# A change to a kernel

A Trainium2 kernel in Tile. Each change is traced through the code before it is run; then its result is given, and at the end why.

## The inputs

From the reference program:

~~~python
D_MODEL = 1024
BATCH = 1
SEQ = 256
DEPTH = 2
GRID_W = 64
CTX_LEN = 256
HEAD_DIM = 64
RET_HEADS = 4
RET_DK = 64
RET_DV = 128
RET_CHUNK = 128
NA_HEADS = 8
NA_ROWS = 8
NA_COLS = 16
GQA_Q_HEADS = 8
GQA_KV_HEADS = 2
GQA_GROUP = GQA_Q_HEADS // GQA_KV_HEADS
Q_BLOCK = 128
D_FF = 4 * D_MODEL
ROPE_BASE = 10000.0
NORM_EPS = 1e-6
NEG_INF = -1e30
RET_QK_W = RET_HEADS * RET_DK
RET_V_W = RET_HEADS * RET_DV
NA_W = NA_HEADS * HEAD_DIM
GQA_Q_W = GQA_Q_HEADS * HEAD_DIM
GQA_KV_W = GQA_KV_HEADS * HEAD_DIM
SPLIT_SIZES = (RET_QK_W, RET_QK_W, RET_V_W, RET_V_W, NA_W, NA_W, NA_W,
               GQA_Q_W, GQA_KV_W, GQA_KV_W, D_MODEL, D_MODEL, D_MODEL)
SPLIT_POINTS = tuple(int(v) for v in np.cumsum(SPLIT_SIZES)[:-1])
IN_W = int(sum(SPLIT_SIZES))
kernel_name = "hybrid_retention_natten_gqa_dit_block"
_drawn_inputs = setup_inputs
def setup_inputs(seed: int = 0) -> dict:
    key = jax.random.key(seed)
    ks = jax.random.split(key, 24)
    f32 = jnp.float32
    d = D_MODEL
    def nrm(k, shape, scale):
        return jax.random.normal(k, shape, f32) * scale
    decay_base = jnp.log(2.0 ** (5.0 + jnp.arange(RET_HEADS, dtype=f32)) - 1.0)
    return {
        "x": nrm(ks[0], (BATCH, SEQ, d), 1.0),
        "c": nrm(ks[1], (BATCH, d), 1.0),
        "ctx": nrm(ks[2], (BATCH, CTX_LEN, d), 1.0),
        "c_ctx": nrm(ks[3], (d,), 1.0),
        "w_mod": nrm(ks[4], (DEPTH, d, 6 * d), 0.5 * d ** -0.5),
        "b_mod": nrm(ks[5], (DEPTH, 6 * d), 0.02),
        "g_pre_mix": 1.0 + nrm(ks[6], (DEPTH, d), 0.1),
        "g_post_mix": 1.0 + nrm(ks[7], (DEPTH, d), 0.1),
        "g_pre_mlp": 1.0 + nrm(ks[8], (DEPTH, d), 0.1),
        "g_post_mlp": 1.0 + nrm(ks[9], (DEPTH, d), 0.1),
        "w_in": nrm(ks[10], (DEPTH, d, IN_W), d ** -0.5),
        "ret_decay_logit": decay_base + nrm(ks[11], (DEPTH, 2, RET_HEADS), 0.1),
        "na_rel_bias": nrm(ks[12], (DEPTH, NA_HEADS, 2 * NA_ROWS - 1, 2 * NA_COLS - 1), 0.1),
        "gqa_q_norm": 1.0 + nrm(ks[13], (DEPTH, HEAD_DIM), 0.1),
        "gqa_k_norm": 1.0 + nrm(ks[14], (DEPTH, HEAD_DIM), 0.1),
        "w_br_ret": nrm(ks[15], (DEPTH, RET_V_W, d), RET_V_W ** -0.5),
        "w_br_na": nrm(ks[16], (DEPTH, NA_W, d), NA_W ** -0.5),
        "w_br_gqa": nrm(ks[17], (DEPTH, GQA_Q_W, d), GQA_Q_W ** -0.5),
        "w_out": nrm(ks[18], (DEPTH, d, d), d ** -0.5),
        "w_mlp_in": nrm(ks[19], (DEPTH, d, D_FF), d ** -0.5),
        "w_mlp_out": nrm(ks[20], (DEPTH, D_FF, d), D_FF ** -0.5),
    }
def setup_inputs(seed=0):
    import zlib
    import numpy as np
    out = dict(_drawn_inputs(seed))
    spreads = {}
    factors = {'na_rel_bias': 8.0, 'gqa_q_norm': 8.0, 'gqa_k_norm': 8.0}
    for name, (base, spread) in spreads.items():
        noise = np.random.default_rng([zlib.crc32(name.encode()), seed]).standard_normal(out[name].shape)
        drawn = base * np.exp(spread * noise) if base else spread * noise
        out[name] = __import__('jax').numpy.asarray(drawn.astype(out[name].dtype))
    for name, factor in factors.items():
        out[name] = (out[name] * factor).astype(out[name].dtype)
    return out
~~~

## The kernel

This version passes the check below. Parts that the changes do not touch are left out, as marked.

~~~python
from contextlib import ExitStack
import numpy as np
import concourse.bass as bass
import concourse.tile as tile
from concourse import mybir
from concourse._compat import with_exitstack
F32 = mybir.dt.float32
F32R = mybir.dt.float32r
I32 = mybir.dt.int32
AF = mybir.ActivationFunctionType
ALU = mybir.AluOpType
AX = mybir.AxisListType
PSUM = bass.MemoryType.PSUM
D = 1024
KC = 8
IN_W = 6912
DFF = 4096
EPS = 1e-6
RQ, RK, RV, RG, NQ, NK, NV, GQ, GK, GA, GB, GC = (
    0, 256, 512, 1024, 1536, 2048, 2560, 3072, 3584, 3840, 4864, 5888)
MANUAL = False
NS = 31
M0A = -28
M0B = -2
MLA = 16
# ... lines 26 to 32 stand in the diff
WSP = 2
NSPL = 7
PB1 = 1
TAIL2 = True
SWAP = (0, 1)
PEO = ((99, 99), (99, 99))
HLD = 2
GAPF = 0
MPE = False
M1A, M1B = 8, 40
# ... lines 43 to 55 stand in the diff
        self.tc, self.engine, self.own = tc, engine, False
    def __getattr__(self, name):
        call = getattr(self.engine, name)
        def go(*a, **k):
            ins = call(*a, **k)
            if Ordered.on or self.own:
                self.tc.keep_in_program_order(ins)
            return ins
        return go
@with_exitstack
def kernel_body(
    ctx: ExitStack,
    tc: tile.TileContext,
    x: bass.AP,
    xc: bass.AP,
    ccol: bass.AP,
    w_mod: bass.AP,
    b_mod: bass.AP,
# ... lines 74 to 77 left out
    relb: bass.AP,
# ... lines 79 to 90 left out
):
    nc = tc.nc
    v_, s_, t_ = Ordered(tc, nc.vector), Ordered(tc, nc.scalar), Ordered(tc, nc.tensor)
    const = ctx.enter_context(tc.tile_pool(name="const", bufs=1))
# ... lines 95 to 98 left out
    wrp = ctx.enter_context(tc.tile_pool(name="wrp", bufs=WR))
    whp = ctx.enter_context(tc.tile_pool(name="whp", bufs=WH))
    wlp = ctx.enter_context(tc.tile_pool(name="wlp", bufs=WH))
# ... lines 102 to 104 left out
    st = {}
    def S(name, dt=F32R):
        return sp.tile([128, 2, 512], dt, tag="s", name=name)
    def HL(name, n=512):
        if n == 512:
            t = S(name)
            return t[:, 0, :], t[:, 1, :]
        t = st.pop(("half", name), None)
        o = 512
        if t is None:
            t = st["half", name] = S(name)
# ... lines 116 to 118 left out
    def T(name, w=512):
        return tp.tile([128, w], F32, tag="t", name=name)
# ... lines 121 to 124 left out
    def att(name="pa"):
        return atp.tile([128, 512], F32, tag="at", name=name)
    def f(ap):
        return ap.bitcast(F32)
    def ts(o, i, s1, s2, o0, o1):
        v_.tensor_scalar(out=o, in0=i, scalar1=s1, scalar2=s2, op0=o0, op1=o1)
    def tt(o, a, b, op):
        return v_.tensor_tensor(out=o, in0=a, in1=b, op=op)
    def stt(o, a, s, b, o0, o1):
        v_.scalar_tensor_tensor(out=o, in0=a, scalar=s, in1=b, op0=o0, op1=o1)
    def split(src, hi, lo, scale=None):
        if scale is None:
            s_.copy(hi, src)
            tt(lo, src, f(hi), ALU.subtract)
        else:
            s_.activation(hi, src, AF.Copy, scale=scale)
            stt(lo, src, scale, f(hi), ALU.mult, ALU.subtract)
    def rsqrt(y, v, a):
        ts(y.bitcast(I32), v.bitcast(I32), -0.5, 1597463007.0, ALU.mult, ALU.add)
        for _ in range(3):
            stt(a, y, -0.5, v, ALU.mult, ALU.mult)
            tt(a, a, y, ALU.mult)
            stt(y, a, 1.5, y, ALU.add, ALU.mult)
    def mm3(ps, a, b, first, last):
        (ah, al), (bh, bl) = a, b
        t_.matmul(ps, ah, bh, start=first, stop=False)
        t_.matmul(ps, ah, bl, start=False, stop=False)
        t_.matmul(ps, al, bh, start=False, stop=last)
    def mm3_pair(outs, keeps, moves):
        for p, (i, j) in enumerate(((0, 0), (0, 1), (1, 0))):
            for o, a, b in zip(outs, keeps, moves):
                t_.matmul(o, a[i], b[j], start=(p == 0), stop=(p == 2))
    ident = const.tile([128, 128], F32, tag="ident", name="ident")
    cosT = const.tile([128, 256], F32, tag="cosT", name="cosT")
    sinT = const.tile([128, 256], F32, tag="sinT", name="sinT")
    rel = const.tile([128, 2, 256], F32, tag="rel", name="rel")
    sel = const.tile([128, 20], F32, tag="sel", name="sel")
# ... lines 162 to 167 stand in the diff
    onesf = const.tile([128, 128], F32, tag="onesf", name="onesf")
    gp = const.tile([128, 4, 8], F32, tag="gp", name="gp")
    gq_gain = const.tile([128, 4], F32, tag="gain", name="gain")
    lgt = const.tile([128, 16], F32, tag="lgt", name="lgt")
    lgn = const.tile([128, 16], F32, tag="lgn", name="lgn")
    lg256 = const.tile([128, 16], F32, tag="lg256", name="lg256")
    queue = []
    loaded = [0]
    pending = []
    def wload(spec):
        ap, k, n, raw_only = spec
        raw = wrp.tile([128, 1024], F32, tag="wr", name="wr")
        nc.sync.dma_start(out=raw.rearrange("p (k n) -> p k n", k=k), in_=ap)
        return raw
    def wsplit(spec, raw):
        ap, k, n, raw_only = spec
        if raw_only:
            return (raw.rearrange("p (k n) -> p k n", k=k),)
        hi = whp.tile([128, 1024], F32R, tag="wh", name="wh")
        lo = wlp.tile([128, 1024], F32R, tag="wl", name="wl")
        s_.copy(hi, raw)
        tt(lo, raw, f(hi), ALU.subtract)
        return (hi.rearrange("p (k n) -> p k n", k=k), lo.rearrange("p (k n) -> p k n", k=k))
    def wspec(w, r0, nk, c0, n, raw_only=False):
        return (w[r0:r0 + 128 * nk, c0:c0 + n].rearrange("(k p) n -> p k n", p=128), nk, n, raw_only)
# ... lines 193 to 262 stand in the diff
                    w = slice(128 * i, 128 * i + 128)
                    mm3(pr[i], (w_[0][:, k, w], w_[1][:, k, w]), hpair(kc, 512), kc == 0, kc == 7)
# ... lines 265 to 304 stand in the diff
        return [([], go)]
    def mod_pe(l, vec):
        name = ("sh1", "sc1", "gt1", "sh2", "sc2", "gt2")[vec]
        def fin(half, ps):
            r = T("r1")
            s_.copy(r[0:1, :], ps[0:1, :])
            gb = T("gb")
            nc.gpsimd.dma_start(
                out=gb, in_=gpost[l, vec // 3, half * 512:half * 512 + 512].partition_broadcast(128))
            bb = T("bb")
            nc.gpsimd.dma_start(
                out=bb, in_=b_mod[l, vec * D + half * 512:vec * D + half * 512 + 512].partition_broadcast(128))
            if half == 0:
                st[l, name, 0] = S("G0", F32)
            pg = att("pg")
            t_.matmul(pg, onesf[0:1, :], r[0:1, :], start=True, stop=True)
            tt(bb, pg, bb, ALU.add)
            tt(st[l, name, 0][:, half, :], bb, gb, ALU.mult)
        def step(half, q):
            def go(ws):
                if q == 0:
                    st["modps"] = mmt("modps")
                ps = st["modps"]
                for k in range(2):
                    kc = 2 * q + k
                    t_.matmul(ps[0:2, :], cs[:, kc, :], ws[0][:, k, :], start=(kc == 0), stop=(kc == 7))
                if q == 3:
                    fin(half, ps)
            return go
        return [([wspec(w_mod[l], 256 * q, 2, vec * D + half * 512, 512, True)], step(half, q))
                for half in range(2) for q in range(4)]
    def mod_dve(l, vec, streams):
        name = ("sh1", "sc1", "gt1", "sh2", "sc2", "gt2")[vec]
        gate = vec in (2, 5)
        M = {}
        def fin1():
            for s in streams:
                a = st.pop(("acc", s))
                M[s] = [S("ahi"), S("alo")]
                split(a, *M[s])
        def fin2():
            if gate:
                for s in streams:
                    G = S(f"G{s}", F32)
                    st[l, name, s] = G
                    for half in range(2):
                        if s == streams[0]:
                            gb = T("gb")
                            st["gb", half] = gb
                            nc.gpsimd.dma_start(
                                out=gb, in_=gpost[l, vec // 3, half * 512:half * 512 + 512].partition_broadcast(128))
                        pg = att("pg")
                        t_.matmul(pg, ones, M[s][0][:, half, :], start=True, stop=False)
                        t_.matmul(pg, ones, M[s][1][:, half, :], start=False, stop=True)
                        tt(G[:, half, :], pg, st["gb", half], ALU.mult)
                return
            ns = len(streams)
            M["r"] = []
            for half in range(2):
                ps = att("pmr")
                for s in streams:
                    for p in range(2):
                        t_.matmul(ps, oneh[:, s, :], M[s][p][:, half, :],
                                  start=(s == 0 and p == 0), stop=(s == ns - 1 and p == 1))
                r = T("r2")
                s_.copy(r[0:2, :], ps[0:2, :])
                M["r"].append(r)
        def fin3():
            o = smp.tile([128, 8, 2], F32, tag=name, name=name, bufs=2)
            st[l, name] = o
            pt = att("pm")
            for half in range(2):
                for j in range(4):
                    jj = 8 * half + 2 * j
                    t_.transpose(pt[:, jj:jj + 2], M["r"][half][0:2, 128 * j:128 * j + 128], ident[0:2, 0:2])
            pt3 = pt[:, 0:16].rearrange("p (j e) -> p j e", e=2)
            for s in streams:
                if vec in (0, 3):
                    v_.tensor_copy(o[:, :, s], pt3[:, :, s])
                else:
                    stt(o[:, :, s], pt3[:, :, s], 1.0, gp[:, 2 * l + vec // 3, :], ALU.add, ALU.mult)
# ... lines 386 to 395 stand in the diff
                    a = st["acc", s]
                    stt(a, w, cs[:, kc, s:s + 1], brow if kc == 0 else a, ALU.mult, ALU.add)
            return go
        fins = [fin1, fin2] if gate else [fin1, fin2, fin3]
        o = [([], step(kc)) for kc in range(8)]
        for g in fins:
            o += [([], lambda ws, g=g: g())] + [([], lambda ws: None)] * GAPF
        return o
    def stats(ms, n, eps, name):
        v = sm(name + "v", 4)
        y = sm(name + "y", 4)
        a = sm(name + "a", 4)
        ts(v[:, 0:n], ms[:, 0:n], eps, -0.5, ALU.add, ALU.mult)
        ts(y[:, 0:n].bitcast(I32), v[:, 0:n].bitcast(I32), -0.5, 519526879.0, ALU.mult, ALU.add)
        cols = [slice(i, i + 1) for i in range(n)]
        for _ in range(3):
            for c in cols:
                stt(a[:, c], y[:, c], y[:, c], v[:, c], ALU.mult, ALU.mult)
            for c in cols:
                stt(y[:, c], a[:, c], 1.5, y[:, c], ALU.add, ALU.mult)
        return y
    def pre_sq(s):
        X = st["X"]
        ms = sm("pms", 4)
        z = st.pop(("zx", s), None)
        for t in range(2):
            j = z[t] if z else S("xj", F32)
            s_.activation(j, X[2 * s + t], AF.Square, scale=1.0 / 32.0, accum_out=ms[:, t:t + 1])
# ... lines 424 to 434 left out
    def pre_tr(kp, s):
        pt = att("ph")
        for j in range(2):
            kc = 2 * kp + j
            for t in range(2):
                t_.transpose(pt[:, 256 * j + 128 * t:256 * j + 128 * t + 128],
                             st["xn", s][t][:, 128 * kc:128 * kc + 128], ident)
        return pt
    def pre_h(l, which, kp, s, pt, js=(0, 1), h32=None):
        sh, sc = ("sh1", "sc1") if which == 0 else ("sh2", "sc2")
        A, B = st[l, sc], st[l, sh]
        if h32 is None:
            h32 = T("h32")
        for j in js:
            kc = 2 * kp + j
            if s == 0:
                st["hT"][kc] = HL("hT", 256 if l and which else 512)
            h = st["hT"][kc]
            c = slice(256 * s, 256 * s + 256)
            i = slice(256 * j, 256 * j + 256)
            s_.activation(h32[:, i], pt[:, i], AF.Identity, scale=A[:, kc, s:s + 1], bias=B[:, kc, s:s + 1])
            v_.tensor_copy(h[0][:, c], h32[:, i])
            tt(h[1][:, c], h32[:, i], f(h[0][:, c]), ALU.subtract)
    def pre_steps(l, which, s):
        return [([], lambda ws: pre_xn(s, pre_sq(s)))] + [
            ([], lambda ws, kp=kp: pre_h(l, which, kp, s, pre_tr(kp, s))) for kp in range(4)]
    def post(l, gname, tb, z, ms, eps):
        y = stats(ms, 1, eps, "q")
        X = st["X"][tb]
        stt(X, z, y[:, 0:1], X, ALU.mult, ALU.add)
        st.setdefault(("zx", tb // 2), []).append(z)
    def load_x(ntb):
        if "X" not in st:
            st["X"] = []
        for tb in range(len(st["X"]), ntb):
            X = S("X", F32)
# ... lines 471 to 474 left out
    def mid():
        for u in st.pop("mid", ()):
            u()
    def hpair(kc, n):
        h = st["hT"][kc]
        return (h[0][:, 0:n], h[1][:, 0:n])
    def projA(l, c0, n, done):
        def go(ws):
            ps = mmt()
            for kc in range(8):
                if kc == 4:
                    mid()
                mm3(ps[:, 0:n], (ws[0][:, kc, :], ws[1][:, kc, :]), hpair(kc, n), kc == 0, kc == 7)
            done(ps)
        return ([wspec(w_in[l], 0, 8, c0, 128)], go)
    def projB(l, c0, done):
        steps = []
        def step(q):
            def go(ws):
                if q == 0:
                    st["pB"] = [mmt(f"pB{i}") for i in range(4)]
                for tb in range(4):
                    if tb == 2:
                        mid()
                    for k in range(2):
                        kc = 2 * q + k
                        h = st["hT"][kc]
                        c = slice(128 * tb, 128 * tb + 128)
                        mm3(st["pB"][tb], (h[0][:, c], h[1][:, c]), (ws[0][:, k, :], ws[1][:, k, :]), kc == 0, kc == 7)
# ... lines 504 to 506 left out
        for q in range(4):
            steps.append(([wspec(w_in[l], 256 * q, 2, c0, 512)], step(q)))
        return steps
    def rope(q):
        sh = T("rsh")
        v_.stream_shuffle(out=sh[:, 0:256], in_=q[:, 0:256], mask=[(i + 16) % 32 for i in range(32)])
        tt(q[:, 0:256], q[:, 0:256], cosT, ALU.mult)
        tt(sh[:, 0:256], sh[:, 0:256], sinT, ALU.mult)
        tt(q[:, 0:256], q[:, 0:256], sh[:, 0:256], ALU.add)
    def decay_setup(l):
        lgs = slice(8 * l, 8 * l + 8)
        for h in range(4):
            d = S("D", F32)
            d4 = d.rearrange("p a (g b) -> p a g b", g=2)
            t1, t2 = T("d1"), T("d2")
# ... lines 522 to 525 left out
            ts(t1, rl, 0.0, lf, ALU.max, ALU.mult)
            ts(t2, rl, 0.0, nb, ALU.min, ALU.mult)
            tt(t1, t1, t2, ALU.add)
            s_.activation(d4[:, :, 1, :], two(t1), AF.Exp)
            t3 = T("d3")
            s_.activation(t3, rl, AF.Exp, scale=lf, bias=lg256[:, 8 * l + h:8 * l + h + 1])
            s_.activation(d4[:, :, 0, :], rel, AF.Exp, scale=nb, bias=lg256[:, 8 * l + 4 + h:8 * l + 5 + h])
            tt(d4[:, :, 0, :], d4[:, :, 0, :], two(t3), ALU.add)
            st[l, "D", h] = d
    def ret_units(l, n):
        lat_only = n == 256
        units = []
        def s1(pair):
            def go():
                q, k = st["rq"][pair], st["rk"][pair]
                halves = (slice(0, 64), slice(64, 128))
# ... lines 542 to 551 left out
                for ks, qs, part in groups:
                    ps = [att("ra") for _ in hs]
                    w = 512 // len(ks)
                    for i, kk in enumerate(ks):
                        o = slice(w * i, w * i + w)
# ... lines 557 to 559 left out
                    for h, t in zip(hs, ps):
                        d = st[l, "D", h].rearrange("p a (g b) -> p a g b", g=2)
                        a32 = T("a32")
                        tt(a32.rearrange("p (a b) -> p a b", a=2), t.rearrange("p (a b) -> p a b", a=2), part(d), ALU.mult)
                        a = S("ahl")
                        split(a32, a[:, 0, :], a[:, 1, :])
                        st["rA", h].append(a)
            return go
        def s2(h):
            def go():
                at = st.pop(("rA", h))
                o = att("ro")
                vv = st["rv"]
                e = slice(128 * h, 128 * h + 128)
                if lat_only:
                    todo = [(i, at[i // 2], slice(256 * (i % 2), 256 * (i % 2) + 256), slice(0, 256)) for i in range(4)]
                else:
                    todo = [(2 + i, at[1 + i], slice(0, 512), slice(0, 512)) for i in range(2)]
                    todo += [(i, at[0], slice(256 * i, 256 * i + 256), slice(0, 256)) for i in range(2)]
                for z, (i, a, c, oc) in enumerate(todo):
                    mm3(o[:, oc], (vv[i][:, 0, e], vv[i][:, 1, e]), (a[:, 0, c], a[:, 1, c]), z == 0, z == 3)
                if h == 0:
                    st["ro"] = [S("ro", F32) for _ in range(2)]
                s_.copy(st["ro"][h // 2][:, h % 2, 0:n], o[:, 0:n])
            return go
        def s3():
            nb = n // 128
            pm = att("rms")
            for h in range(4):
                sq = T("rsq")
                s_.activation(sq[:, 0:n], st["ro"][h // 2][:, h % 2, 0:n], AF.Square)
                for tb in range(nb):
                    t_.matmul(pm[:, 4 * tb + h:4 * tb + h + 1], sq[:, 128 * tb:128 * tb + 128], sel[:, 0:1],
                              start=True, stop=True)
            v, y, a = sm("r4v", 16), sm("r4y", 16), sm("r4a", 16)
            w = slice(0, 4 * nb)
            v_.tensor_scalar_add(out=v[:, w], in0=pm[:, w], scalar1=EPS)
            rsqrt(y[:, w], v[:, w], a[:, w])
            pt = att("rmt")
            for tb in range(nb):
                t_.transpose(pt[0:4, 128 * tb:128 * tb + 128], y[:, 4 * tb:4 * tb + 4], ident)
            hl = S("rinv4")
            split(pt[0:4, 0:n], hl[0:4, 0, 0:n], hl[0:4, 1, 0:n])
            st["rinv4"] = hl
        def s4(h):
            def go():
                if h == 0:
                    st["yret"] = []
                pb = att("rb")
                for p in range(2):
                    t_.matmul(pb[:, 0:n], selr[:, 128 * h:128 * h + 128], st["rinv4"][0:4, p, 0:n],
                              start=(p == 0), stop=(p == 1))
                o = st["ro"][h // 2][:, h % 2, 0:n]
                tt(o, o, st["rg"][h // 2][:, h % 2, 0:n], ALU.mult)
                tt(o, o, pb[:, 0:n], ALU.mult)
                y = HL("yret", n)
                split(o, *y)
# ... lines 617 to 626 left out
    def attn_units(l, n, kind):
# ... lines 628 to 630 left out
        def scores(outs, hs, qc, kc_):
            if na:
                q, k = st["nq"][hs[0] // 2], st["nk"][hs[0] // 2]
                rows = [slice(64 * (h % 2), 64 * (h % 2) + 64) for h in hs]
                mm3_pair(outs, [(q[0][r, qc], q[1][r, qc]) for r in rows], [(k[0][r, kc_], k[1][r, kc_]) for r in rows])
            else:
                for ps, h in zip(outs, hs):
                    q, k = st["gq"][h // 2][h % 2], st["gk"][h // 4]
                    t_.matmul(ps, q[:, qc], k[:, 0, kc_], start=True, stop=False)
                    t_.matmul(ps, q[:, qc], k[:, 1, kc_], start=False, stop=True)
# ... lines 641 to 645 left out
        def s1(hs, qb):
            def latent():
                c = slice(128 * qb, 128 * qb + 128)
                pss = [att("sl") for _ in hs]
                scores(pss, hs, c, slice(0, 512))
                for h, ps in zip(hs, pss):
                    nm = sm("nm", 2)
                    if na:
                        bt = st["bt", h]
                        b0 = (2 - 2 * qb) * 64
                        m1 = sm("m1", 2)
                        v_.tensor_tensor_reduce(out=ps[:, 0:256], in0=ps[:, 0:256], in1=bt[:, b0:b0 + 256],
                                                scale=1.0, scalar=-3.0e38, op0=ALU.add, op1=ALU.max,
# ... lines 659 to 666 left out
                    p = T("P")
                    su = sm("su", 2)
                    s_.activation(p, ps, AF.Exp, scale=sc, bias=nm[:, 0:1], accum_out=su[:, 0:1])
# ... lines 670 to 672 left out
            def context():
                pss = [att("sc") for _ in hs]
                for b in range(2):
                    c = slice(256 + 128 * b, 384 + 128 * b)
                    scores([ps[:, 256 * b:256 * b + 256] for ps in pss], hs, c, slice(256, 512))
                for h, ps in zip(hs, pss):
# ... lines 679 to 681 left out
                        v_.tensor_scalar_mul(out=nm, in0=m1, scalar1=-1.0)
                    else:
                        stt(nm, m1, -1.0, st["qsc"][:, 2:4, h], ALU.mult, ALU.mult)
                    p = T("P")
                    for b in range(2):
                        c = slice(256 * b, 256 * b + 256)
                        sc = 1.0 if na else st["qsc"][:, 2 + b, h:h + 1]
                        s_.activation(p[:, c], ps[:, c], AF.Exp, scale=sc, bias=nm[:, b:b + 1], accum_out=su[:, b:b + 1])
                    v_.reciprocal(out=su, in_=su)
                    for b in range(2):
                        c = slice(256 * b, 256 * b + 256)
                        v_.tensor_scalar_mul(out=p[:, c], in0=p[:, c], scalar1=su[:, b:b + 1])
                    st.setdefault(("P", yname, h), []).append(p)
            def go():
# ... lines 696 to 702 stand in the diff
            def go():
                P = st.pop(("P", yname, h))
                PT = []
                for g in range(2 if lat_only else 3):
                    pt = att("pt")
                    for a in range(2):
                        for b in range(2):
                            if g == 0:
                                src = P[b][:, 128 * a:128 * a + 128]
                            elif lat_only:
                                src = P[b][:, 256 + 128 * a:384 + 128 * a]
                            elif a == 0:
                                src = P[b][:, 128 + 128 * g:256 + 128 * g]
                            else:
                                src = P[2][:, 256 * b + 128 * g - 128:256 * b + 128 * g]
                            t_.transpose(pt[:, 256 * a + 128 * b:256 * a + 128 * b + 128], src, ident)
                    p = S("PT")
                    split(pt, p[:, 0, :], p[:, 1, :])
# ... lines 721 to 723 left out
        def s3(h):
            def go():
                PT = st.pop(("PT", yname, h))
                o = att("po")
                if lat_only:
                    todo = [(i, PT[i // 2], slice(256 * (i % 2), 256 * (i % 2) + 256), slice(0, 256)) for i in range(4)]
                else:
                    todo = [(2 + i, PT[1 + i], slice(0, 512), slice(0, 512)) for i in range(2)]
                    todo += [(i, PT[0], slice(256 * i, 256 * i + 256), slice(0, 256)) for i in range(2)]
                for z, (i, P, c, oc) in enumerate(todo):
                    v = vsl(h, i)
                    for p in range(2):
                        t_.matmul(o[:, oc], v, P[:, p, c], start=(z == 0 and p == 0), stop=(z == 3 and p == 1))
                if h == 0:
                    st[yname] = []
                if h % 2 == 0:
                    st["y32"] = T("y32")
                y = st["y32"]
                tl = T("ylo")
                s_.copy(tl[0:64, 0:n], o[64:128, 0:n])
                tt(y[64 * (h % 2):64 * (h % 2) + 64, 0:n], o[0:64, 0:n], tl[0:64, 0:n], ALU.add)
                if h % 2:
                    yo = HL(yname, n)
                    split(y[:, 0:n], *yo)
# ... lines 748 to 758 left out
        d1, d2, d3 = ORD[l]
        for t in range(8 + max(d1, d2, d3) // 3 + 1):
# ... lines 761 to 766 left out
    def mixer(l):
# ... lines 768 to 770 left out
        def r_q(which):
            def done(ps, nn, sc):
                q = T("rqk")
                s_.activation(q[:, 0:nn], ps[:, 0:nn], AF.Copy, scale=sc)
                rope(q)
                o = HL(which, nn)
                split(q[:, 0:nn], *o)
                st.setdefault(which, []).append(o)
            return done
        def reset(ws):
            for nm_ in ("rq", "rk", "rv", "nq", "nk", "nv", "gq"):
                st.pop(nm_, None)
        steps.append(([], reset))
        def rg_done(c):
            def done(ps):
                if c == 0:
                    st["rg"] = [S("rg", F32) for _ in range(2)]
                t = T("rgt")
                s_.activation(t[:, 0:n], ps[:, 0:n], AF.Tanh, scale=0.5)
                stt(st["rg"][c // 2][:, c % 2, 0:n], t[:, 0:n], 1.0, ps[:, 0:n], ALU.add, ALU.mult)
# ... lines 791 to 798 left out
        else:
            st["qkdone"] = lambda i, ps: r_q("rk" if i // 2 else "rq")(ps, 512, 0.125 if i // 2 else 1.0)
            steps += prologue()
            steps.append(([], lambda ws: st.pop("X")))
        steps.append(([], lambda ws: decay_setup(l)))
        def v_done(which):
            def done(tb, ps):
                o = S(which)
                if which == "nv":
                    v4 = o.rearrange("p a b -> p (a b)").rearrange("p (h t e) -> p h t e", h=8, t=2)
                    split(ps.rearrange("p (h e) -> p h e", h=8), v4[:, :, 0, :], v4[:, :, 1, :])
                else:
                    split(ps, o[:, 0, :], o[:, 1, :])
# ... lines 812 to 815 left out
        def gkv(ws4):
            ss = sm("gss", 8)
            kvs = []
            for pr in range(2):
                ps = mmt("gkv")
                for t in range(2):
                    tb = 2 * pr + t
                    c = slice(128 * tb, 128 * tb + 128)
                    for kc in range(8):
                        w = ws4[2 * (kc // 4):2 * (kc // 4) + 2]
                        h = st["hT"][kc]
                        mm3(ps[:, 256 * t:256 * t + 256], (h[0][:, c], h[1][:, c]),
                            (w[0][:, kc % 4, :], w[1][:, kc % 4, :]), kc == 0, kc == 7)
                kv = T("kv")
                s_.copy(kv, ps)
                kvs.append(kv)
                k3 = kv.rearrange("p (t e) -> p t e", t=2)[:, :, 0:128]
                sq = T("ksq")
                sq3 = sq[:, 0:256].rearrange("p (t e) -> p t e", t=2)
                tt(sq3, k3, k3, ALU.mult)
                v_.tensor_reduce(out=ss[:, 4 * pr:4 * pr + 4], in_=sq[:, 0:256].rearrange("p (a e) -> p a e", e=64),
                                 axis=AX.X, op=ALU.add)
            v, y, a = sm("gkv_v", 8), sm("gkv_y", 8), sm("gkv_a", 8)
            ts(v, ss, 1.0 / 64.0, EPS, ALU.mult, ALU.add)
            rsqrt(y, v, a)
            gv = S("gv")
            pt = att("gkt")
            for tb in range(4):
                kv = kvs[tb // 2]
                o = 256 * (tb % 2)
                c = slice(128 * tb, 128 * tb + 128)
# ... lines 847 to 909 left out
        def merge_steps(b, g0, yname, i=0):
# ... lines 911 to 981 left out
        lo, hi = PEO[l]
        for i, m in enumerate(main):
            order = lo <= i < hi
# ... lines 985 to 991 left out
    def gemm_b_steps(w, r0, nk, act, tbs, done, end=False):
        steps = []
        def step(ch, qs):
            def go(ws):
                if qs[0] == 0:
                    st["pO"] = {i: mmt(f"pO{i}") for i in tbs}
                for tb in tbs:
                    c = slice(128 * tb, 128 * tb + 128)
                    for i, q in enumerate(qs):
                        for k in range(2):
                            kc = 2 * q + k
                            a = st[act][kc]
                            mm3(st["pO"][tb], (a[0][:, c], a[1][:, c]), (ws[2 * i][:, k, :], ws[2 * i + 1][:, k, :]),
                                kc == 0, kc == nk - 1)
# ... lines 1006 to 1008 left out
        for ch in range(2):
# ... lines 1010 to 1012 left out
            for g in qs:
                steps.append(([wspec(w, r0 + 256 * q, 2, 512 * ch, 512) for q in g], step(ch, g)))
        return steps
    def wout_steps(l, s):
        def done(ch, tb, ps):
            if ch == 0:
# ... lines 1019 to 1022 left out
                st["z"].append(S("z", F32))
                st["zms"].append(smp.tile([128, 4], F32, tag="zms", name="zms", bufs=6))
            z, ms = st["z"][tb], st["zms"][tb]
            j = T("zj")
            s_.activation(j, ps, AF.Square, scale=1.0 / 32.0, accum_out=ms[:, 1 + ch:2 + ch])
            tt(z[:, ch, :], ps, st[l, "gt1", tb // 2][:, ch, :], ALU.mult)
            if ch == 1:
                tt(ms[:, 0:1], ms[:, 1:2], ms[:, 2:3], ALU.add)
                post(l, "gt1", tb, z, ms, 4.0 * EPS)
        return gemm_b_steps(w_out[l], 0, 8, "yT", (2 * s, 2 * s + 1), done, END[l][s])
    def mlp_steps(l, pre):
# ... lines 1034 to 1036 left out
        def m1(q, c, streams):
            def go(ws):
# ... lines 1039 to 1043 left out
                k = slice(256 * streams[0], 256 * streams[-1] + 256)
                ps = mmt()[:, k]
                for kc in range(8):
                    h = st["hT"][kc]
                    mm3(ps, (ws[0][:, kc, :], ws[1][:, kc, :]), (h[0][:, k], h[1][:, k]), kc == 0, kc == 7)
                r = T("rl")[:, k]
                s_.activation(r, ps, AF.Relu)
                s_.activation(r, r, AF.Square)
                split(r, o[0][:, k], o[1][:, k])
            return ([wspec(w_m1[l], 0, 8, 1024 * q + 128 * c, 128)], go)
        def done(q):
            def go(ch, tb, ps):
                if q == 0 and ch == 0:
                    if tb == 0:
                        st["z"] = []
                    st["z"].append(S("z", F32))
# ... lines 1060 to 1062 left out
                else:
                    tt(z[:, ch, :], z[:, ch, :], ps, ALU.add)
                if q == 3:
# ... lines 1066 to 1068 left out
                    j = T("zj")
                    s_.activation(j, z[:, ch, :], AF.Square, scale=1.0 / 32.0, accum_out=ms[:, 1 + ch:2 + ch])
                    tt(z[:, ch, :], z[:, ch, :], st[l, "gt2", tb // 2][:, ch, :], ALU.mult)
                    if ch == 1:
                        tt(ms[:, 0:1], ms[:, 1:2], ms[:, 2:3], ALU.add)
                        post(l, "gt2", tb, z, ms, EPS)
            return go
        def last(ch, tb, ps):
            if ch == 0:
                if tb == 0:
                    st["z"], st["zms"] = [], []
                st["z"].append(S("z", F32))
                st["zms"].append(smp.tile([128, 4], F32, tag="zms", name="zms", bufs=6))
            z, ms = st["z"][tb], st["zms"][tb]
            j = T("zj")
            s_.activation(j, ps, AF.Square, scale=1.0 / 32.0, accum_out=ms[:, 1 + ch:2 + ch])
            tt(z[:, ch, :], ps, st[l, "gt2", 0][:, ch, :], ALU.mult)
            if ch == 1:
                tt(ms[:, 0:1], ms[:, 1:2], ms[:, 2:3], ALU.add)
# ... lines 1088 to 1092 left out
        def put(tb):
            X, z, y = st["X"][tb], st["z"][tb], st["y", tb]
            for a in range(2):
                stt(X[:, a, :], z[:, a, :], y[:, 0:1], X[:, a, :], ALU.mult, ALU.add)
# ... lines 1097 to 1113 left out
            if q < 3:
                steps += gemm_b_steps(w_m2[l], 1024 * q, 8, "u", (0, 1, 2, 3), done(q))
            else:
                steps += gemm_b_steps(w_m2[l], 1024 * q, 8, "u", (0, 1), done(q))
                steps += [None]
                steps += gemm_b_steps(w_m2[l], 1024 * q, 8, "u", (2, 3), done(q))
        return steps
    def setup():
        nc.sync.dma_start(out=cc, in_=ccol)
        nc.gpsimd.dma_start(out=ident, in_=ident_in)
        nc.gpsimd.dma_start(out=gp, in_=gpre)
        nc.gpsimd.dma_start(out=sel, in_=sel_in)
        v_.memset(brow, 0.0)
        th = sm("cth", 8, 2)
# ... lines 1128 to 1133 stand in the diff
        nc.gpsimd.dma_start(out=sinT, in_=sin_in)
        nc.gpsimd.dma_start(out=rel, in_=rel_in)
        nc.gpsimd.dma_start(out=gq_gain, in_=gains)
        sel4 = T("sel4")
        nc.gpsimd.dma_start(out=sel4[0:4], in_=sel4_in)
        v_.tensor_copy(selr, sel4[0:4])
        v_.memset(onesf, 1.0)
        v_.tensor_copy(ones, onesf)
        v_.tensor_copy(oneh[:, 0, :], brow[:, 0, 0:128])
        v_.tensor_copy(oneh[:, 1, :], brow[:, 0, 0:128])
        v_.tensor_copy(oneh[:, 0, 0:1], onesf[:, 0:1])
        v_.tensor_copy(oneh[:, 1, 1:2], onesf[:, 0:1])
        a, b, e, p = sm("lga", 16), sm("lgb", 16), sm("lge", 16), sm("lgp", 16)
        ts(a, lgt, -1.0, None, ALU.mult, ALU.bypass)
        tt(a, a, lgt, ALU.min)
        s_.activation(e, a, AF.Exp)
        v_.tensor_scalar_add(out=a, in0=e, scalar1=2.0)
        v_.reciprocal(out=a, in_=a)
        tt(e, e, a, ALU.mult)
        tt(b, e, e, ALU.mult)
        v_.memset(p, 2.0 / 17.0)
        for k in (15, 13, 11, 9, 7, 5, 3, 1):
            tt(p, p, b, ALU.mult)
            v_.tensor_scalar_add(out=p, in0=p, scalar1=2.0 / k)
        tt(p, p, e, ALU.mult)
        stt(lgt, lgt, 0.0, p, ALU.min, ALU.subtract)
        v_.tensor_scalar_mul(out=lgn, in0=lgt, scalar1=-1.0)
        v_.tensor_scalar_mul(out=lg256, in0=lgt, scalar1=256.0)
    def mods(*a):
        o = []
        for l, vec, streams in a:
            o += mod_dve(l, vec, streams)
        return o
    def weave_steps(main, fill):
        o, k = [], 0
        for i, m in enumerate(main):
            o.append(m)
            while k < len(fill) and (k + 1) * len(main) <= (i + 1) * len(fill):
# ... lines 1172 to 1209 left out
    specs = [s for ws, _ in steps for s in ws]
# ... lines 1211 to 1219 left out
    def cut():
        k = done_s[0]
        if k in held:
            with tc.issue_after(held[k].ins):
                ready[k] = wsplit(specs[k], raws.pop(k))
        else:
            ready[k] = wsplit(specs[k], raws.pop(k))
        done_s[0] += 1
    held = {}
    def ahead(i):
        lim = min(bars) if bars else len(specs)
        while done_l[0] < min(len(specs), i + LD):
            raws[done_l[0]] = wload(specs[done_l[0]])
            done_l[0] += 1
            if done_s[0] < min(done_l[0], i + SPL, lim):
                cut()
        while done_s[0] < min(done_l[0], i + SPL, lim):
            cut()
    def run():
        i = 0
        for ws, go in steps:
            if go is barrier:
                for k in range(HLD):
                    held[bars[0] + k] = st["xn_ins"]
                bars.pop(0)
                continue
            if ws and i == 0:
                with tc.issue_after(st["hold_sp"].ins), tc.issue_after(st["hold_act"].ins):
                    ahead(i + len(ws) - 1)
            elif ws:
                ahead(i + len(ws) - 1)
            got = ()
            for _ in ws:
                got += tuple(ready.pop(i))
# ... lines 1254 to 1260 left out
_INS = ['x', 'xc', 'ccol', 'w_mod', 'b_mod', 'gpre', 'gpost', 'w_in', 'decay', 'relb', 'gains', 'w_br', 'w_out',
        'w_m1', 'w_m2', 'ident', 'cos', 'sin', 'rel', 'sel', 'sel4']
def _constants():
# ... lines 1264 to 1274 left out
    sel = np.zeros((128, 20), np.float32)
    for h in range(4):
        sel[:, 4 * h + h] = 1.0 / 128.0
    sel[0:64, 16] = 1.0 / 64.0
    sel[64:128, 17] = 1.0 / 64.0
    sel[[0, 2, 4], 18] = 1.0
    sel[[1, 3, 4], 19] = 1.0
# ... lines 1282 to 1327 left out
~~~

## The check

Each version is built for the chip and then run in the instruction-level simulator with its race detector on. The run must end, and the outputs must be finite and agree with the reference within bounds. A version can fail by a data race, a semaphore race, a deadlock, NaN or inf, wrong values, a read of memory that it has not written, or a refusal by the build. The simulator fills memory that was never written with NaN and refuses most reads of bytes that still belong to an earlier tile. Tile gives a tile its slot at its first write; tiles of one tag take their slots in the order in which the code first writes them, while other ready work may be reordered; a deadlock over slots is found when the kernel is built. The race detector takes semaphore waits and drains, with what follows from them, as order. Queue order serves between TensorE's matmuls and transposes, except in the row-tile case below; on another engine it does not order a compute instruction's write after an earlier compute instruction's read, whatever the distance. It also counts as data races, when nothing orders them, two engines on one PSUM bank and 32-partition quadrant, reads included; two matmuls from different row tiles of one tiling mode into one bank and quadrant; and two Pool instructions in which different Q7 cores both read or both write the same 16 partitions, the cores being counted from each operand's start partition. A wait on an engine's compute instruction covers its earlier compute instructions. Most reads of SBUF or PSUM bytes last written under another tensor's name are refused, padding included.

## Change 1, to the kernel above

~~~diff
--- before.py
+++ after.py
@@ -26,7 +26,6 @@
 MLB = 2
 NT = 8
 NB2 = 5
-C1 = 0
 WR = 3
 WH = 3
 WLD = 3
@@ -43,13 +42,9 @@
 XLATE = True
 END = ((0, 0), (1, 0))
 ORD = ((0, 4, 5), (0, 4, 8))
-RW = 2
-PLD = 4
 FILL = (((0, 9), (9, 21), (21, 33)), ((0, 9), (7, 22), (22, 39)))
-PLAN = ["c4 t0 a0 c5 r0 f0 h0 c9 g0 c13",
-        "a1 t1 r1 c14 f1 h1 c18",
-        "a2 r2 c19 g1 t2 f2 h2",
-        "a3 t3 r3 c20 f3 h3 g2"]
+PLAN = "t0 a0 c0 r0 f0 d0 h0 g0 a1 r1 t1 c1 f1 d1 h1 a2 r2 t2 g1 c2 f2 d2 h2 a3 r3 t3 g2 c3 f3 d3 h3"
+GATE = 14
 class Ordered:
     on = False
     def __init__(self, tc, engine):
@@ -162,6 +157,9 @@
     selr = const.tile([4, 512], F32R, tag="selr", name="selr")
     cc = const.tile([128, 8, 2], F32, tag="cc", name="cc")
     cs = const.tile([128, 8, 2], F32, tag="cs", name="cs")
+    csz = const.tile([128, 8, 32], F32, tag="csz", name="csz")
+    selp = const.tile([128, 2], F32, tag="selp", name="selp")
+    late = const.tile([128, 1], F32, tag="late", name="late")
     brow = const.tile([128, 2, 512], F32, tag="brow", name="brow")
     ones = const.tile([128, 128], F32R, tag="ones", name="ones")
     oneh = const.tile([128, 2, 128], F32R, tag="oneh", name="oneh")
@@ -193,70 +191,64 @@
     def prologue():
         pr = []
         M = {}
-        raw, rdy = {}, {}
+        raw, hi, rdy = {}, {}, {}
         md = lambda kp: [wspec(w_mod[0], 512 * hf, 4, v * D + 256 * kp, 256) for v in range(2) for hf in range(2)]
         gm = lambda kp: [wspec(w_in[0], 256 * kp, 2, RQ, 512)]
         wts = md(0) + gm(0) + md(1) + gm(1) + md(2) + gm(2) + md(3) + gm(3)
-        mi = (0, 5, 10, 15)
-        gi = (4, 9, 14, 19)
-        def load(n):
-            while len(raw) < min(n, len(wts)):
-                i = len(raw)
-                ap, k, _, _ = wts[i]
-                t = S("pr", F32) if i % RW else wrp.tile([128, 2, 512], F32, tag="wr", name="pr")
+        flat = lambda t, k: t.rearrange("p a b -> p (a b)").rearrange("p (k n) -> p k n", k=k)
+        def load():
+            for i, (ap, k, _, _) in enumerate(wts):
+                t = wrp.tile([128, 2, 512], F32, tag="wr", name="pr") if i % 5 == 4 and i < 15 else S("pr", F32)
                 raw[i] = t
-                st["hold_sp"] = nc.sync.dma_start(
-                    out=t.rearrange("p a b -> p (a b)").rearrange("p (k n) -> p k n", k=k), in_=ap)
-        def cut(n):
-            while len(rdy) < min(n, len(wts)):
-                i = len(rdy)
-                load(i + PLD)
-                t, k = raw[i], wts[i][1]
-                hi = whp.tile([128, 2, 512], F32R, tag="wh", name="pwh") if i % 3 == 0 else S("pwh")
-                lo = wlp.tile([128, 2, 512], F32R, tag="wl", name="pwl") if i % 3 == 0 else S("pwl")
-                st["hold_act"] = s_.copy(hi, t)
-                st["hold"] = tt(lo, t, f(hi), ALU.subtract)
-                rdy[i] = [u.rearrange("p a b -> p (a b)").rearrange("p (k n) -> p k n", k=k) for u in (hi, lo)]
+                st["hold_sp"] = nc.sync.dma_start(out=flat(t, k), in_=ap)
+                if i == GATE:
+                    st["late"] = nc.gpsimd.tensor_copy(out=late, in_=t[:, 0, 0:1])
+        def cast(kp):
+            hi[kp] = whp.tile([128, 2, 512], F32R, tag="wh", name="pwh")
+            st["hold_act"] = s_.copy(hi[kp], raw[5 * kp + 4])
+        def cut(kp):
+            lo = wlp.tile([128, 2, 512], F32R, tag="wl", name="pwl")
+            st["hold"] = tt(lo, raw[5 * kp + 4], f(hi[kp]), ALU.subtract)
+            rdy[kp] = [flat(u, 2) for u in (hi[kp], lo)]
         def init():
-            msr = S("msr")
-            v_.tensor_copy(msr[:, 0, :], brow[:, 0, :])
-            v_.tensor_copy(msr[:, 1, :], brow[:, 0, :])
-            msr = msr.rearrange("p a b -> p (a b)").rearrange("p (k m) -> p k m", k=8)
-            v_.tensor_copy(msr[:, :, 0:2], cs)
-            tt(msr[:, :, 2:4], cs, f(msr[:, :, 0:2]), ALU.subtract)
-            M["msr"] = msr
+            M["bias"] = [S("bias", F32) for _ in range(2)]
+            for i, t in enumerate(M["bias"]):
+                v_.memset(t, 0.0)
+                for kp in range(2):
+                    c = 512 * i + 256 * kp
+                    nc.gpsimd.dma_start(
+                        out=t[0:2, kp, :].rearrange("o (v n) -> o v n", v=2),
+                        in_=b_mod[0, 0:2 * D].partition_broadcast(2).rearrange("o (v n) -> o v n", v=2)[:, :, c:c + 256])
+            v_.memset(selp, 0.0)
+            for j in range(4):
+                r = slice(32 * j, 32 * j + 2)
+                v_.tensor_copy(selp[r, :], ident[r, r])
             for n_ in ("sh1", "sc1"):
                 st[0, n_] = smp.tile([128, 8, 2], F32, tag=n_, name=n_, bufs=2)
             pr.extend(mmt(f"pr{i}") for i in range(4))
         def mod(kp):
-            ps = att("modps")
+            ps = M["ps", kp] = att("modps")
             for i in range(4):
                 v, hf = i // 2, i % 2
-                w = rdy[mi[kp] + i]
+                w = flat(raw[5 * kp + i], 4)
                 for k in range(4):
-                    for p in range(2):
-                        t_.matmul(ps[:, 256 * v:256 * v + 256], M["msr"][:, 4 * hf + k, :], w[p][:, k, :],
-                                  start=(hf == 0 and k == 0 and p == 0), stop=(hf == 1 and k == 3 and p == 1))
-            M["ps", kp] = ps
+                    t_.matmul(ps[32 * k:32 * k + 32, 256 * v:256 * v + 256], csz[:, 4 * hf + k, :], w[:, k, :],
+                              start=(hf == 0), stop=(hf == 1))
         def row(kp):
-            s_.copy(st["r5", kp][0:4, :], M["ps", kp][0:4, :])
-        def bias(kp):
-            r5 = st["r5", kp] = T("r5")
-            nc.gpsimd.dma_start(out=r5[4:5, :].rearrange("o (v n) -> o v n", v=2),
-                                in_=b_mod[0:1, 0:2 * D].rearrange("o (v n) -> o v n", v=2)[:, :, 256 * kp:256 * kp + 256])
+            r = M["r", kp] = T("r5")
+            tt(r, M["ps", kp], M["bias"][kp // 2][:, kp % 2, :], ALU.add)
         def fin(kp):
-            r5 = st.pop(("r5", kp))
+            r = M.pop(("r", kp))
             pt = att("pm")
             for j in range(4):
-                t_.matmul(pt[:, 2 * j:2 * j + 2], r5[0:5, 128 * j:128 * j + 128], sel[0:5, 18:20],
-                          start=True, stop=True)
+                t_.matmul(pt[:, 2 * j:2 * j + 2], r[:, 128 * j:128 * j + 128], selp, start=True, stop=True)
             p3 = pt[:, 0:8].rearrange("p (j e) -> p j e", e=2)
             hs = slice(2 * kp, 2 * kp + 2)
             v_.tensor_copy(st[0, "sh1"][:, hs, :], p3[:, 0:2, :])
             for s in range(2):
                 stt(st[0, "sc1"][:, hs, s], p3[:, 2:4, s], 1.0, gp[:, 0, hs], ALU.add, ALU.mult)
         def gemm(kp):
-            w_ = rdy[gi[kp]]
+            w_ = rdy[kp]
             for k in range(2):
                 for i in range(4):
                     kc = 2 * kp + k
@@ -265,40 +257,37 @@
         def go(ws):
             Ordered.on = True
             load_x(4)
-            load(PLD)
-            for kp in range(2):
-                bias(kp)
+            load()
             init()
             sq = [pre_sq(0)]
             pre_xn(0, sq[0])
             sq.append(pre_sq(1))
-            cut(C1)
             pre_xn(1, sq[1])
-            for kp, plan in enumerate(PLAN):
-                for c in plan.replace("_", " ").split():
-                    o, n = c[0], int(c[1:])
-                    if o == "c":
-                        cut(n)
-                    elif o == "a":
-                        mod(n)
-                    elif o == "r":
-                        row(n)
-                    elif o == "t":
-                        ph = [pre_tr(n, s) for s in range(2)]
-                    elif o == "f":
-                        fin(n)
-                        if n < 2:
-                            bias(n + 2)
-                    elif o == "h":
-                        h32 = [T("h32") for _ in range(2)]
-                        for j in range(2):
-                            for s in range(2):
-                                pre_h(0, 0, n, s, ph[s], (j,), h32[s])
-                    elif o == "g":
-                        gemm(n)
+            ph = {}
+            for c in PLAN.split():
+                o, n = c[0], int(c[1:])
+                if o == "c":
+                    cast(n)
+                elif o == "d":
+                    cut(n)
+                elif o == "a":
+                    mod(n)
+                elif o == "r":
+                    row(n)
+                elif o == "t":
+                    ph[n] = [pre_tr(n, s) for s in range(2)]
+                elif o == "f":
+                    fin(n)
+                elif o == "h":
+                    h32 = [T("h32") for _ in range(2)]
+                    for j in range(2):
+                        for s in range(2):
+                            pre_h(0, 0, n, s, ph[n][s], (j,), h32[s])
+                elif o == "g":
+                    gemm(n)
             Ordered.on = False
             gemm(3)
-            with tc.issue_after(st["hold"].ins):
+            with tc.issue_after(st["hold"].ins), tc.issue_after(st["late"].ins):
                 setup2()
             for i in range(4):
                 st["qkdone"](i, pr[i])
@@ -386,10 +375,11 @@
         def step(kc):
             def go(ws):
                 w = mrp.tile([128, 2, 512], F32, tag="mr", name="mr")
-                nc.gpsimd.dma_start(
-                    out=w, in_=w_mod[l, 128 * kc:128 * kc + 128, vec * D:vec * D + D].rearrange("p (a n) -> p a n", a=2))
-                if kc == 0:
-                    nc.gpsimd.dma_start(out=brow[0:1], in_=b_mod[l:l + 1, vec * D:vec * D + D].rearrange("o (a n) -> o a n", a=2))
+                with tc.issue_after(st["late"].ins):
+                    nc.gpsimd.dma_start(
+                        out=w, in_=w_mod[l, 128 * kc:128 * kc + 128, vec * D:vec * D + D].rearrange("p (a n) -> p a n", a=2))
+                    if kc == 0:
+                        nc.gpsimd.dma_start(out=brow[0:1], in_=b_mod[l:l + 1, vec * D:vec * D + D].rearrange("o (a n) -> o a n", a=2))
                 for s in streams:
                     if kc == 0:
                         st["acc", s] = S("acc", F32)
@@ -696,7 +686,8 @@
                 if na and qb == 0:
                     for h in hs:
                         bt = st["bt", h] = btp.tile([128, 384], F32, tag="bt", name="bt")
-                        nc.gpsimd.dma_start(out=bt, in_=relb[l, h])
+                        with tc.issue_after(st["late"].ins):
+                            nc.gpsimd.dma_start(out=bt, in_=relb[l, h])
                 context() if qb == 2 else latent()
             return go
         def s2(h):
@@ -1128,6 +1119,8 @@
         s_.activation(th, cc, AF.Tanh, scale=0.5)
         stt(th, th, 1.0, cc, ALU.add, ALU.mult)
         v_.tensor_scalar_mul(out=cs, in0=th, scalar1=0.5)
+        v_.memset(csz, 0.0)
+        v_.tensor_copy(csz[:, :, 0:2], cs)
     def setup2():
         nc.gpsimd.dma_start(out=lgt, in_=decay.partition_broadcast(128))
         nc.gpsimd.dma_start(out=cosT, in_=cos_in)
~~~

### Trace

1. Hunks in order.
 - Constants: `C1`, `RW`, `PLD` go; `PLAN` becomes one string; `GATE = 14`.
 - Const pool: `csz` [128,8,32], `selp` [128,2] and `late` [128,1], all F32.
 - `prologue`: all 20 weight tiles load at once (tags `s` and `wr`). Only the four `w_in` tiles are split (tags `wh`, `wl`). `mod` multiplies raw F32 into four 32-partition quadrants of one `at` bank. Bias comes from two `s` tiles; `fin` sums through `selp`.
 - `go`: a flat plan loop; `setup2` is also queued behind `late`.
 - `mod_dve` and the `bt` load: Pool DMAs go behind `late`.
 - `setup`: fills `csz`.

2. Removed names. Could any survive? `load`, `cut` and `bias` were the printed users of `PLD`, `RW` and `C1`, and `mi`, `gi` were used only in `mod` and `gemm`; all are rewritten. `gemm` takes `rdy[kp]`, set by `cut(kp)` to `[flat(hi), flat(lo)]`, which it indexes as `w_[0]`, `w_[1]`. The names agree.

3. Load order. `wts` is md(0) at 0–3, gm(0) at 4, md(1) at 5–8, gm(1) at 9, and so on to gm(3) at 19. `raw[5 * kp + i]` is therefore md(kp) and `raw[5 * kp + 4]` is gm(kp). Within md, i = 2v + hf, matching `v, hf = i // 2, i % 2`. Tiles 4, 9 and 14 take the `wr` slots (`WR = 3`); tile 19 is an `s` tile.

4. Slots of tag `s`. Does the larger demand deadlock? X takes 4, raw 17 and bias 2, which is 23; `xj` adds 4, making 27. The body of `pre_xn` is left out; if `xn` takes four fresh tiles the count is at most 31, equal to `NS = 31` if that is the pool's count (its line is left out). The first tile after that is `hT` in `h0`. By then `a0` has read raw 0–3, freeing four, and it waits for no later `s` tile. Each kp frees four raw tiles and takes two `hT`. At kp = 3, tiles 15–18 go after `a3` and 19 after `d3`. The first writes follow code order with a release always ahead, so no cycle is seen.

5. Tags `wh` and `wl` have `WH = 3`. `c3` and `d3` reuse slot 0, last read by `g0`, which stands far earlier in the plan. Tag `wr` is reused only by later weight loads, which wait for the readers of 4, 9 and 14, the Pool copy included. That closes these three tags.

6. Bank use under `at`. The peak within one kp is two `ph`, one `modps` and one `pm`, so four, as in the old sequence `t0 a0 ... r0 f0`. In `a1 r1 t1 f1`, the kp = 0 banks were read by `r0`, `f0` and `h0`, all earlier in program order. No bank is needed before its reader has been issued.

7. `mod` accumulation. For kp = 0, i = 0 (v = 0, hf = 0), k = 0..3 writes `ps[32k:32k+32, 0:256]` with `start=True`; i = 1 adds with `stop=True`; i = 2 starts columns 256–511. Does a start destroy an open group? The Trainium skill's PSUM page says `first_mm` clears bits, not data, over the bank times the quadrants written. With M = 32 that is quadrant k alone. The v = 0 group of that quadrant is finished when i = 2 starts, so its data stay. No group is open across a start in its own quadrant.

8. Tiling legality. `csz[:, kc, :]` is [128,32], K = 128 from partition 0, so every matmul uses the same row tile; only the column tile 0, 32, 64, 96 differs, matching the output's start partition. The TensorE page allows exactly those, and the race rule concerns different row tiles. Both operands are F32, with 256 columns. How the builder infers the column position is not printed, so a small build risk remains.

9. Are all bytes of `ps` written before `row` reads [128,512]? Four quadrants of 32 rows times two 256-column halves cover it. Rows 2–31 of each quadrant come from zero columns: `v_.memset(csz, 0.0)` then `v_.tensor_copy(csz[:, :, 0:2], cs)`, so they are finite zeros. `row` has one PSUM and one SBUF input, which VectorE allows.

10. Bias tile. It is memset whole, then rows 0–1 receive `b_mod` columns c = 512i + 256kp for both v. With n = kp overall, c = 256n, and `M["bias"][n // 2][:, n % 2, :]` has layout (v, 256), matching `ps`. The bias lands once per stream, in quadrant 0 only, so the later sum counts it once.

11. `selp`. The rows 32j and 32j+1 get `ident[r, r]`, a 2×2 identity; the rest is zero. `fin` gives out[:, 2j+e] = Σ over quadrants of row 32q+e, which is stream e. Columns j = 0,1 are sh1 chunks 2kp, 2kp+1 and j = 2,3 are sc1. The contraction index is `4 * hf + k` against rows 512hf + 128k of `w_mod`. Arithmetic holds, and in unsplit F32.

12. Does the `late` copy create a wait cycle? It sits on Pool ahead of the bias DMAs, and `r0` needs those. `late` waits only for sync DMA 14, whose slot is free from the outset by step 3. `late` is 128 partitions from 0 to 0, so each Q7 core stays on its own partitions.

13. Is `st["late"]` set before `mod_dve` and `bt` use it? The weaving is left out. `mod_dve` already overwrote `brow[0:1]`, whose zeros `setup2` copies to `oneh` inside the prologue; its steps therefore had to follow the prologue, and `late` is set in it. Attention follows the projections too.

14. Space: the const pool grows by 1024 B plus two padded small tiles, about 1.1 KiB; other pool sizes are left out, so the total cannot be formed.

15. Order at the end: `hold` is the subtract of `d3`, and `hold_act`, `hold_sp` are the last cast and load. All are set before `setup2` and the first `ahead`, and neither `late` nor `hold` depends on anything queued behind it.

16. Weighing. No certain fault was found. The riskiest new access is the four-quadrant accumulation in `ps`, closed by `start=(hf == 0)` with one quadrant per k. What remains is space and the builder's acceptance of F32 column tiles. The forecast is that this version passes.

Verdict before the run: it passes the check (chance of passing: 79 in 100).

### Result

The version passed the check. It also gave the right result on a Trainium2 chip.

## Why change 1 passed

A near version read memory that it had not written, or went out of bounds:

~~~text
RuntimeError: Attempt to read data for sbuf tensor selp_97 (id: 15) accessed memory that's partially uninitialized
~~~

From that version to this one:

~~~diff
--- before.py
+++ after.py
@@ -220,4 +220,5 @@
                         out=t[0:2, kp, :].rearrange("o (v n) -> o v n", v=2),
                         in_=b_mod[0, 0:2 * D].partition_broadcast(2).rearrange("o (v n) -> o v n", v=2)[:, :, c:c + 256])
+            v_.memset(selp, 0.0)
             for j in range(4):
                 r = slice(32 * j, 32 * j + 2)
~~~

The place most easily broken is the new cross-quadrant sum in `fin`: `t_.matmul(pt[:, 2 * j:2 * j + 2], r[:, 128 * j:128 * j + 128], selp, start=True, stop=True)` reads all 128 partitions of `selp`, while the loop `v_.tensor_copy(selp[r, :], ident[r, r])` writes only rows 32j and 32j+1 for j = 0..3, eight rows of 128. `v_.memset(selp, 0.0)` writes the other 120.

The near version lacks exactly that memset, and its message names `selp_97` as "partially uninitialized". The message does not name the reader; it is likely the first `fin` matmul, since no other printed line reads `selp`. The rule, that a read of unwritten memory is refused, comes from the check and the message.

For the arithmetic those 120 rows need only be finite: the matching rows of `r` are zero already, because columns 2 to 31 of `csz` and the other rows of the bias tiles are zero. NaN there would still spoil the sum.

The same care covers the other operands: `v_.memset(csz, 0.0)` precedes the copy into columns 0:2, `v_.memset(t, 0.0)` precedes the two-row bias DMAs, and M = 32 in four quadrants fills every row of `ps` that `row` reads. By the Trainium skill's PSUM page a start clears bits, not data, over the bank and the quadrants written. The second 256-column group starts in a quadrant only after the first has ended there, so the first's sums stay.

The trace in hindsight. Step 11 decided it: "the rest is zero" covers the 120 unwritten rows, though it does not quote the memset or ask who writes them before `fin` reads. Steps 7, 9 and 10 close the accumulation, the bytes of `ps` and the bias.

Step 2 is false in naming `bias` among the users of `PLD`, `RW` and `C1`: it used none of them, and `go` held `load(PLD)` and `cut(C1)`. Those lines are rewritten too, so its conclusion stands.

Step 12's "It sits on Pool ahead of the bias DMAs" holds for the order of the code; `r0` does need the first bias tile, but no printed line fixes the order in the queue. In either order the absence of a cycle rests on load 14 needing no released slot.

Steps 4, 13 and 14 rest on left-out lines. The result settles step 8's doubt about F32 column tiles, the space doubt and the slot doubt; the chip run was right too.

To carry over. When a matmul is widened to contract over all 128 partitions and its selector is filled by row slices, count the rows written against the rows read and find the line that writes the rest before the first read.
